# A change to a kernel

A Trainium2 kernel in Tile. Each change is traced through the code before it is run; then its result is given, and at the end why.

## The inputs

From the reference program:

~~~python
D_MODEL = 1024
BATCH = 1
SEQ = 512
DEPTH = 2
N_A = DEPTH // 2
N_B = DEPTH - N_A
RET_HEADS = 4
RET_QK_DIM = D_MODEL // RET_HEADS
RET_V_DIM = 2 * RET_QK_DIM
RET_V_TOTAL = RET_HEADS * RET_V_DIM
RET_CHUNK = 128
A_IN_WIDTH = 2 * D_MODEL + 2 * RET_V_TOTAL
SWA_HEAD_DIM = 64
SWA_Q_HEADS = D_MODEL // SWA_HEAD_DIM
SWA_KV_HEADS = SWA_Q_HEADS // 8
SWA_GROUP = SWA_Q_HEADS // SWA_KV_HEADS
SWA_Q_WIDTH = SWA_Q_HEADS * SWA_HEAD_DIM
KV_WIDTH = SWA_KV_HEADS * SWA_HEAD_DIM
WINDOW = 128
BLOCK = 128
REL_BUCKETS = 32
REL_MAX_DIST = 128
EPS = 1e-6
DEPTH_2 = 1
D_MIX = D_MODEL
MLA_HEADS = 4
MLA_NOPE = 128
MLA_ROPE = 64
MLA_QK = MLA_NOPE + MLA_ROPE
MLA_V = 128
MLA_Q_LORA = 384
MLA_KV_LORA = 256
DIFF_HEADS = 4
DIFF_DQK = 64
DIFF_DV = 2 * DIFF_DQK
IN_MLA = MLA_Q_LORA + MLA_KV_LORA + MLA_ROPE
IN_DIFF_Q = DIFF_HEADS * 2 * DIFF_DQK
IN_DIFF_V = DIFF_HEADS * DIFF_DV
IN_COLS = IN_MLA + 2 * IN_DIFF_Q + IN_DIFF_V
ROPE_THETA = 10000.0
Q_BLOCK = 128
RMS_EPS = 1e-6
def setup_inputs(seed=0):
    out = dict(first_inputs(seed))
    for name, value in second_inputs(seed + 1).items():
        if name != "x":
            out[name + "_2"] = value
    return out
def setup_inputs(seed=0):
    import zlib
    import numpy as np
    out = dict(_drawn_inputs(seed))
    spreads = {}
    factors = {'kv_norm_g': 8.0,
     'k_norm_g': 8.0,
     'b_norm_g': 8.0,
     'b_q_norm_g': 8.0,
     'b_sinks': 6.701,
     'ada_b_2': 4.533,
     'norm1_g_2': 8.0,
     'mla_q_lat_g_2': 22.472,
     'mla_w_q_up_2': 5.953,
     'mla_kv_lat_g_2': 24.598,
     'mla_w_kv_up_2': 3.583,
     'mla_q_g_2': 25.12,
     'mla_k_g_2': 8.0,
     'diff_q_g_2': 64.0,
     'diff_k_g_2': 64.0,
     'diff_lq1_2': 64.0,
     'diff_lk1_2': 64.0,
     'diff_lq2_2': 200.0,
     'diff_lk2_2': 8.0,
     'diff_subln_g_2': 200.0,
     'norm2_g_2': 8.0,
     'peer_w_q_2': 3.006,
     'peer_sub_keys_2': 3.026,
     'peer_u_2': 3.343,
     'peer_v_2': 3.0}
    for name, (base, spread) in spreads.items():
        noise = np.random.default_rng([zlib.crc32(name.encode()), seed]).standard_normal(out[name].shape)
        drawn = base * np.exp(spread * noise) if base else spread * noise
        out[name] = __import__('jax').numpy.asarray(drawn.astype(out[name].dtype))
    for name, factor in factors.items():
        out[name] = (out[name] * factor).astype(out[name].dtype)
    return out
~~~

## The kernel

This version passes the check below. Parts that the changes do not touch are left out, as marked.

~~~python
import itertools
import math
from contextlib import ExitStack
import numpy as np
import concourse.bass as bass
import concourse.tile as tile
from concourse import mybir
from concourse._compat import with_exitstack
from concourse.masks import make_identity
F32 = mybir.dt.float32
F32R = mybir.dt.float32r
BF16 = mybir.dt.bfloat16
I32 = mybir.dt.int32
U32 = mybir.dt.uint32
AF = mybir.ActivationFunctionType
OP = mybir.AluOpType
AX = mybir.AxisListType
P = 128
S = 512
NT = S // P
D = 1024
KT = D // P
ND = NT - 1
W2 = 2 * P
NEG = -1.0e30
EPS = 1e-6
def consts():
    f = np.float32
    out = {}
    ang = (1.0 / (f(10000.0) ** np.linspace(0.0, 1.0, 128, dtype=f))).astype(f)
    pos = np.arange(S, dtype=f)
    a = (pos[None, :] * ang[:, None]).astype(f).astype(np.float64)
    out["xcos"] = np.cos(a).astype(f)
    out["xsin"] = np.sin(a).astype(f)
    gam = 1.0 - 2.0 ** (-5.0 - np.arange(4, dtype=np.float64))
    diff = np.arange(S)[None, :] - np.arange(P)[:, None]
    dec = np.where(diff[:, None, :] >= 0, gam[None, :, None] ** np.maximum(diff, 0)[:, None, :], 0.0) / 16.0
    out["dec"] = dec.astype(f)
    half = 32
    inv = (1.0 / (f(10000.0) ** (np.arange(half, dtype=f) / f(half)))).astype(f)
    a = (np.arange(S, dtype=f)[:, None] * inv[None, :]).astype(f).astype(np.float64)
    out["rcos"] = np.cos(a).astype(f)
    out["rsin"] = np.sin(a).astype(f)
    d = np.arange(384) - 127
    dd = np.maximum(d, 0)
    big = 16 + (np.log(np.maximum(dd, 1).astype(f) / f(16)) / f(math.log(128 / 16)) * f(16)).astype(np.int32)
    bucket = np.where(dd < 16, dd, np.minimum(big, 31))
    oh = np.zeros((64, 384), f)
    ok = (d >= 0) & (d < 128)
    for u in range(384):
        if ok[u]:
            oh[bucket[u], u] = 1.0
        else:
# ... lines 54 to 60 stand in the diff
@with_exitstack
def tile_kernel(ctx: ExitStack, tc: tile.TileContext, I: dict, out: bass.AP):
    nc = tc.nc
    RIGHT = "right"
    cst = ctx.enter_context(tc.tile_pool(name="cst", bufs=1))
    xp = ctx.enter_context(tc.tile_pool(name="xp", bufs=1))
    sm = ctx.enter_context(tc.tile_pool(name="sm", bufs=4))
    dr = ctx.enter_context(tc.tile_pool(name="dr", bufs=1, space=bass.MemoryType.DRAM))
    ac = ctx.enter_context(ExitStack())
    wp = ac.enter_context(tc.tile_pool(name="wp", bufs=1))
    act = ac.enter_context(tc.tile_pool(name="act", bufs=1))
    ps_ = ctx.enter_context(ExitStack())
    pm_ = ctx.enter_context(ExitStack())
    ptp = ps_.enter_context(tc.tile_pool(name="ptp", bufs=2, space=bass.MemoryType.PSUM))
    pmm = pm_.enter_context(tc.tile_pool(name="pmm", bufs=3, space=bass.MemoryType.PSUM, side="right"))
    patt = ps_.enter_context(tc.tile_pool(name="patt", bufs=3, space=bass.MemoryType.PSUM))
    uid = [0]
    def nm(s):
        uid[0] += 1
        return f"{s}_{uid[0]}"
    def mm(o, l, r, a, b):
        return nc.tensor.matmul(o, l, r, start=a, stop=b).ins
    def tp(o, s):
        nc.tensor.transpose(o, s, ident)
    x_sb = cst.tile([P, NT, D], F32, name="x_sb")
# ... lines 86 to 100 left out
    def split(hi, lo, src, scale=None):
# ... lines 102 to 107 left out
    def wload(parts, nk, n, scale=None, pairs=False):
# ... lines 109 to 121 left out
        for k0, kn, raw in raws:
            for k2 in range(0, kn, kp):
# ... lines 124 to 127 left out
                src = raw[:, k2:k2 + k2n, :]
# ... lines 129 to 144 left out
        ps = pmm.tile([P, 512], F32, tag="mm", name=nm("mm"))
# ... lines 146 to 153 left out
        ps = pmm.tile([P, 512], F32, tag="mm", name=nm("mm"))
# ... lines 155 to 170 left out
        ps = ptp.tile([P, 4, P], F32, tag="tp", name=nm("tp"))
# ... lines 172 to 174 left out
    def to_T(src, n, th, tl, t, k0=0):
# ... lines 176 to 184 left out
    def junk(n=D):
        return act.tile([P, D], F32, tag="junk", name=nm("junk"), bufs=4)[:, :n]
# ... lines 187 to 190 left out
    def bcast_row(ap, n, tag, bufs=1, pool=None, eng=None):
# ... lines 192 to 219 left out
        ps = patt.tile([P, 512], F32, tag="att", name=nm("att"))
# ... lines 221 to 241 left out
    with ExitStack() as sa:
        pa = sa.enter_context(tc.tile_pool(name="pa", bufs=1))
# ... lines 244 to 247 left out
        ga = bcast_row(I["a_norm_g"][0], D, "rtmp", pool=pa, eng=nc.sync)
# ... lines 249 to 316 left out
            ps = patt.tile([P, 512], F32, tag="att", name=nm("att"))
# ... lines 318 to 362 left out
        def a_g(h):
            sg = pa.tile([P, NT, 512], F32, tag="sg", name=nm("sg"))
# ... lines 365 to 375 left out
                ps = patt.tile([P, 512], F32, tag="att", name=nm("att"))
# ... lines 377 to 393 left out
        for h in range(4):
# ... lines 395 to 406 left out
            sg = a_g(h)
# ... lines 408 to 411 left out
            for i in range(NT):
                ps = patt.tile([P, 512], F32, tag="att", name=nm("att"))
                for j in range(i + 1):
                    c = slice((i - j) * P, (i - j + 1) * P)
                    mm(ps, pl[j][:, c], vh[:, j, :], j == 0, False)
                    mm(ps, ph[j][:, c], vl[:, j, :], False, False)
                    mm(ps, ph[j][:, c], vh[:, j, :], False, j == i)
                ss = sm.tile([P, 8], F32, tag="ss", name=nm("ss"))
                nc.scalar.activation(junk(512), ps, AF.Square, accum_out=ss[:, 0:1])
                r = rstd(ss[:, 0:1], 1, 1.0 / 512)
                og = junk(512)
                nc.vector.scalar_tensor_tensor(og, ps, r[:, 0:1], sg[:, i, :], op0=OP.mult, op1=OP.mult)
# ... lines 424 to 426 left out
                for c in range(2):
                    ps = gemm_tok(oh, ol, wo[c], 512, 0)
                    xs = x_sb[:, i, c * 512:(c + 1) * 512]
                    nc.vector.tensor_tensor(xs, ps, xs, op=OP.add)
                if h == 3:
                    if i == 0:
                        xh, xl = new_xT()
                    else:
                        norm_b(i - 1, xh, xl)
        norm_b(NT - 1, xh, xl)
# ... lines 437 to 442 stand in the diff
        kT = [pb.tile([P, S], F32, name=f"skT{g}") for g in range(2)]
        vsb = pb.tile([P, NT, P], F32, name="vsb")
        for t in range(NT):
            ps = gemm_tok(xh, xl, ks, 256, t)
            sq = junk(128)
# ... lines 448 to 451 left out
            nc.scalar.copy(vsb[:, t, :], ps[:, 128:256])
            r = rstd(ss[:, 0:2], 2, 1.0 / 64)
            kn = junk(256).rearrange("p (g e d) -> p g e d", g=2, e=2)
            for g in range(2):
                nc.vector.tensor_scalar(kn[:, g], ps[:, g * 64:g * 64 + 64].unsqueeze(1).to_broadcast([P, 2, 64]),
                                        r[:, g:g + 1], None, op0=OP.mult)
            pt = transposes([kn[:, g].rearrange("p a b -> p (a b)") for g in range(2)])
            for g in range(2):
                nc.scalar.activation(kT[g][:, t * P:(t + 1) * P], pt[:, g, :], AF.Copy, scale=gqk[:, 0:1])
        def b_gate(g):
            sg = pb.tile([P, NT, 512], F32, tag="sgb", name=nm("sgb"), bufs=1)
            ks = wchunk([(Wb[:, D + g * 512:D + (g + 1) * 512], 0)], KT, 512, gbs)
            for t in range(NT):
                ps = gemm_tok(xh, xl, ks, 512, t)
                nc.scalar.activation(sg[:, t, :], ps, AF.Silu)
                yield sg
        def b_q(g):
            bt = pb.tile([P, 8, 256], F32, tag="bt", name=nm("bt"), bufs=1)
            nc.sync.dma_start(bt, bass.AP(tensor=e0.tensor, offset=e0.offset + g * 8 * 384,
                                          ap=[[1, P], [384, 8], [1, 256]]))
            qT = pb.tile([P, 4, S], F32, tag="sqT", name=nm("sqT"), bufs=1)
            ssp = patt.tile([P, NT, 8], F32, tag="att", name=nm("att"))
            ks = wchunk([(Wb[:, g * 512:(g + 1) * 512], 0)], KT, 512, gbs)
            for b in range(4):
                ps = gemm_T(xh, xl, ks, b * P)
                nc.scalar.copy(qT[:, b, :], ps)
                sq = pb.tile([P, 512], F32, tag="sq", name=nm("sq"), bufs=2)
# ... lines 479 to 487 left out
        def b_scores(g, t, hf, bt, qT, rq):
# ... lines 489 to 491 left out
            sc = pb.tile([P, 4, 256], F32, tag="sc", name=nm("sc"), bufs=4)
            pse = [patt.tile([P, 2, 256], F32, tag="att", name=nm("att")) for _ in range(2)]
# ... lines 494 to 507 left out
            ng = sm.tile([P, 4], F32, tag="n8", name=nm("n8"))
# ... lines 509 to 551 left out
        units = [(t, hf) for t in range(NT) for hf in range(2)]
        AH = 3
        for g in range(2):
            qs = b_q(g)
            sc, ogs, ohs = {}, {}, {}
            with tc.manual_schedule(engines={mybir.EngineType.PE}):
                gate = b_gate(g)
                next(gate)
                for n in range(AH):
                    sc[n] = b_scores(g, *units[n], *qs)
                    sg = next(gate)
# ... lines 563 to 568 left out
                        po = pmm.tile([P, 8, 64], F32, tag="mm", name=nm("po"))
# ... lines 570 to 580 left out
    with ExitStack() as sc_:
        pc = sc_.enter_context(tc.tile_pool(name="pc", bufs=1, reuse_waits="tile"))
# ... lines 583 to 591 left out
        pcf = first_.enter_context(tc.tile_pool(name="pcf", bufs=1, reuse_waits="tile"))
# ... lines 593 to 598 left out
        cg_ = ExitStack()
        pt_ = cg_.enter_context(tc.tile_pool(name="pt_", bufs=1, side=RIGHT, reuse_waits="tile"))
        tabs = {}
        def rope(dst, src, name, t, n):
            if name not in tabs:
# ... lines 604 to 606 left out
                sg_ = pt_.tile([P, NT, 64], F32, tag="sg" + which, name="sg_" + name)
# ... lines 608 to 614 left out
            cg, sg_ = tabs[name]
            tmp = junk(n * 64).rearrange("p (a b) -> p a b", b=64)
            def tb(x, a, b):
# ... lines 618 to 623 left out
        pq = pq_.enter_context(tc.tile_pool(name="pq", bufs=3, side=RIGHT, reuse_waits="tile"))
# ... lines 625 to 652 left out
            sp = patt.tile([P, NT, nb], F32, tag="att", name=nm("att"))
# ... lines 654 to 666 left out
        def q_up():
            for c in range(2):
                ks = wchunk([(I["mla_w_q_up_2"][0][:, c * 384:(c + 1) * 384], 0)], 3, 384, [gql[:, k:k + 1] for k in range(3)])
                for t in range(NT):
# ... lines 671 to 673 left out
                    nc.scalar.activation(q_.rearrange("p a b -> p (a b)"), ps[:, :384], AF.Copy, scale=rl[:, t:t + 1])
# ... lines 675 to 677 left out
                    nc.vector.tensor_reduce(ss[:, 0:2], sq[:, :, 0:128], axis=AX.X, op=OP.add)
                    nc.vector.tensor_reduce(ss[:, 2:4], sq[:, :, 128:192], axis=AX.X, op=OP.add)
# ... lines 680 to 682 left out
                    nc.vector.tensor_tensor(qn[:, 0:2, :], q_[:, :, 0:128], r[:, 0:2].unsqueeze(2).to_broadcast([P, 2, P]), op=OP.mult)
                    qp = q_[:, :, 128:192]
                    nc.vector.tensor_tensor(qp, qp, r[:, 2:4].unsqueeze(2).to_broadcast([P, 2, 64]), op=OP.mult)
# ... lines 686 to 688 left out
                    nc.scalar.copy(qnT[t // 2][:, 2 * c:2 * c + 2, tl], pt[:, 0:2])
                    nc.scalar.copy(qpT[t // 2][:, c, tl], pt[:, 2])
                    yield
        qu = q_up()
        for _ in range(3):
            next(qu)
        both = pc.tile([P, 4, S], F32R, tag="kdT", name="lkv")
        rk = latent("kv", 384, 2, both[:, 0:2, :], both[:, 2:4, :])
        for _ in qu:
            pass
        vm = pc.tile([P, NT, 4, P], F32, tag="vm", name="vm")
        knT = pc.tile([P, 4, S], F32, tag="knT", name="knT")
        def d_qk(name, c0, dst):
            ks = wchunk([(Wi[:, c0:c0 + 512], 0)], KT, 512)
            for t in range(NT):
                ps = gemm_tok(xh, xl, ks, 512, t)
                qn = normed(ps.rearrange("p (a b) -> p a b", b=64), 8)
                ro = (pq.tile([P, 512], F32, tag="ro", name=nm("ro"), bufs=2).rearrange("p (a b) -> p a b", b=64)
                      if name == "dq" else scr(512, 64))
                rope(ro, qn, name, t, 8)
                yield
# ... lines 710 to 716 stand in the diff
                yield
        dq = d_qk("dq", 704, lambda t: qdT[t // 2][:, :, t % 2 * P:t % 2 * P + P])
        for c in range(2):
            ks = wchunk([(I["mla_w_kv_up_2"][0][:, c * 512:(c + 1) * 512], 0)], 2, 512, [gkl[:, k:k + 1] for k in range(2)])
            for t in range(NT):
                ts = slice(t * P, (t + 1) * P)
                ps = gemm_tok(both[:, 0:2, :], both[:, 2:4, :], ks, 512, t)
                pv = ps.rearrange("p (h e d) -> p h e d", h=2, e=2)
                kr = scr(256, P)
                nc.scalar.activation(kr, pv[:, :, 0, :], AF.Copy, scale=rk[:, t:t + 1])
                nc.scalar.activation(vm[:, t, 2 * c:2 * c + 2, :], pv[:, :, 1, :], AF.Copy, scale=rk[:, t:t + 1])
# ... lines 728 to 730 left out
                nc.vector.tensor_reduce(ss[:, 0:2], sq, axis=AX.X, op=OP.add)
                r = rstd(ss[:, :2], 2, 1.0 / 128)
                nc.vector.tensor_tensor(kr, kr, r[:, 0:2].unsqueeze(2).to_broadcast([P, 2, P]), op=OP.mult)
                pt = transposes([kr[:, i, :] for i in range(2)])
                nc.scalar.activation(knT[:, 2 * c:2 * c + 2, ts], pt[:, :2], AF.Copy, scale=gn[:, 0:1])
                next(dq)
# ... lines 737 to 755 stand in the diff
        def c_scores(i, h):
            n = (i + 1) * P
            ts = slice(i * P, (i + 1) * P)
            qs = slice(i % 2 * P, i % 2 * P + P)
            if h < 4:
                rows = slice((h % 2) * 64, (h % 2) * 64 + 64)
                ps = patt.tile([P, 512], F32, tag="att", name=nm("att"))
                mm(ps[:, :n], qnT[i // 2][:, h, qs], knT[:, h, :n], True, False)
                mm(ps[:, :n], qpT[i // 2][rows, h // 2, qs], kpT[rows, :n], False, False)
                mm(ps[:, ts], identb, cmb, False, True)
                return smax(ps, n, qsc)
            pp = []
            for e in range(2):
                rows = slice(e * 64, e * 64 + 64)
                ps = patt.tile([P, 512], F32, tag="att", name=nm("att"))
                mm(ps[:, :n], qdT[i // 2][rows, h - 4, qs], kdT[rows, h - 4, :n], True, False)
                mm(ps[:, ts], identb, cmb, False, True)
                p, l = smax(ps, n, 0.125)
                nc.vector.reciprocal(l, l)
                pp.append((p, l))
            (p1, l1), (p2, l2) = pp
            nc.vector.tensor_tensor(l2, l2, nlam, op=OP.mult)
            nc.scalar.activation(p2[:, :n], p2[:, :n], AF.Copy, scale=l2)
            nc.vector.scalar_tensor_tensor(p1[:, :n], p1[:, :n], l1, p2[:, :n], op0=OP.mult, op1=OP.add)
            return p1, None
        def c_tr(i, p):
            pt = transposes([p[:, j * P:(j + 1) * P] for j in range(i + 1)])
            pT = pr2.tile([P, 4, P], F32, tag="pT", name=nm("pT"), bufs=2)
            nc.scalar.copy(pT[:, :i + 1], pt[:, :i + 1])
            return pT
        def c_pv(i, h, pT, po):
            for j in range(i + 1):
                v = vm[:, j, h, :] if h < 4 else vd[:, j, (h - 4) * P:(h - 3) * P]
                mm(po[:, h % 4, :], pT[:, j, :], v, j == 0, j == i)
        def c_end(i, h, po, rl4):
            mx = junk(512)
            y = mx.rearrange("p (a b) -> p a b", a=4)
            if h == 3:
                nc.vector.tensor_tensor(y, po, rl4.unsqueeze(2).to_broadcast([P, 4, P]), op=OP.mult)
            else:
                sy = 2.0 ** -40
                nc.scalar.activation(y, po, AF.Copy, scale=sy)
                yc = scr(512, P)
                nc.vector.tensor_scalar(yc, y, 2.0 ** 25, -(2.0 ** 25), op0=OP.min, op1=OP.max)
                nc.scalar.activation(yc, yc, AF.Square)
                ss = sm.tile([P, 8], F32, tag="ss", name=nm("ss"))
                nc.vector.tensor_reduce(ss[:, :4], yc, axis=AX.X, op=OP.add)
                mk = sm.tile([P, 4], F32, tag="mk", name=nm("mk"))
                nc.vector.tensor_scalar(mk, ss[:, :4], 2.0 ** 48, None, op0=OP.is_lt)
                r = rstd(ss[:, :4], 4, 1.0 / 128, EPS * sy * sy)
                nc.vector.tensor_tensor(mk, mk, r[:, :4], op=OP.mult)
                nc.vector.tensor_tensor(y, y, mk.unsqueeze(2).to_broadcast([P, 4, P]), op=OP.mult)
# ... lines 808 to 821 stand in the diff
                rls[i] = sm.tile([P, 4], F32, tag="r4", name=nm("r4"))
# ... lines 823 to 834 stand in the diff
            nc.vector.max_index(idx[:, 0:8], vals[:, 0:8], src)
            nc.vector.match_replace(w2, vals[:, 0:8], src, -3.0e38)
            nc.vector.max(vals[:, 8:16], w2)
            nc.vector.max_index(idx[:, 8:16], vals[:, 8:16], w2)
        xd = dr.tile([2, P, D], F32, name="xd")
        h2 = x_sb[:, 0, :]
        svi = x_sb[:, 1, :].rearrange("p (x h a b) -> p x h a b", x=4, h=8, a=2)
# ... lines 842 to 848 stand in the diff
            for c in range(2):
                cs = slice(c * 512, (c + 1) * 512)
                ks = wchunk([(I["w_out_2"][0][:, cs], 0)], KT, 512, [None] * 4 + [gsub[:, 0:1]] * 4)
                for t in ts:
                    ps = gemm_tok(oh, ol, ks, 512, t)
                    tmp = junk(512)
                    nc.vector.tensor_tensor(tmp, ps, g1b[:, cs], op=OP.mult)
                    nc.vector.tensor_tensor(x_sb[:, t, cs], x_sb[:, t, cs], tmp, op=OP.add)
                    if c == 1:
# ... lines 858 to 860 left out
                        xn = h2 if t == 0 else junk()
                        nc.vector.scalar_tensor_tensor(xn, x_sb[:, t, :], r[:, 0:1], gsh[:, 0, :], op0=OP.mult, op1=OP.mult)
                        nc.vector.tensor_tensor(xn, xn, gsh[:, 1, :], op=OP.add)
                        xns.append(xn)
# ... lines 865 to 867 left out
        def r_scores(hp, ts, qT, sk, s, pool):
            ps = patt.tile([P, 2, P], F32, tag="att", name=nm("att"))
            for i in range(2):
                mm(ps[:, i, :], qT[:, i * P:(i + 1) * P], sk, True, True)
            nc.scalar.copy(s, ps)
            for i, t in enumerate(ts):
                top16(sv[t][:, hp // 2, hp % 2, :], si[t][:, hp // 2, hp % 2, :], s[:, i, :], P, pool)
        rq = {}
        def router(hp):
            pool = rq["pool"]
            if hp < 16:
                if hp % 4 == 0:
                    rq["sk", hp // 4] = pool.tile([P, 4, P], F32, tag="skT", name=nm("skT"), bufs=2)
                    nc.sync.dma_start(rq["sk", hp // 4], I["peer_sub_T"][:, hp:hp + 4, :])
                if hp % 2 == 0:
                    rq["ks"] = wchunk([(I["peer_w_q_2"][0][:, hp * P:(hp + 2) * P], 0)], KT, 256)
                ps = pmm.tile([P, 512], F32, tag="mm", name=nm("mm"))
                gemm_half(ps, oh, ol, rq["ks"], hp % 2 * P, 0)
                rq[hp] = pool.tile([P, W2], F32, tag="pqT", name=nm("pqT"), bufs=2)
                nc.scalar.copy(rq[hp], ps[:, :W2])
            if hp:
# ... lines 889 to 943 stand in the diff
    pk = ctx.enter_context(tc.tile_pool(name="pk", bufs=1, side=RIGHT, reuse_waits="tile"))
    ei = pk.tile([P, P], I32, name="ei")
    gs0 = pk.tile([P, P], F32, name="gs0")
# ... lines 947 to 965 stand in the diff
    def hilo():
        return (wp.tile([P, D], F32R, tag="hi", name=nm("hi"), bufs=4),
                wp.tile([P, D], F32R, tag="lo", name=nm("lo"), bufs=4))
    uq = {}
    uraw = {}
    UO = list(range(LA, P)) + list(range(LA))
    def UL(j, eng):
        if j not in uraw:
            js = [UO[UO.index(j) + i] for i in range(2) if UO.index(j) + i < P]
            raw = raw8()
            if len(js) > 1 and js[1] == j + 1:
                nc.sync.dma_start(raw, I["peer_u_T"][j:j + 2].rearrange("a p f -> p a f"))
            else:
                for i, jj in enumerate(js):
                    nc.sync.dma_start(raw[:, i, :], I["peer_u_T"][jj])
            for i, jj in enumerate(js):
                uraw[jj] = raw[:, i, :]
        raw = uraw.pop(j)
        uh, ul = hilo()
        nc.scalar.copy(uh, raw)
        nh = 2 if eng is nc.gpsimd else 1
        for e in range(nh):
            es = slice(e * D // nh, (e + 1) * D // nh)
# ... lines 989 to 991 left out
    def UM(j):
        uh, ul = uq.pop(("hl", j))
        ps = ptp.tile([P, 512], F32, tag="tp", name=nm("pa"))
        for k in range(KT):
            mm(ps[:, :TD], ul[:, k, :], xh[:, k, P:], k == 0, False)
            mm(ps[:, :TD], uh[:, k, :], xl[:, k, P:], False, False)
            mm(ps[:, :TD], uh[:, k, :], xh[:, k, P:], False, k == KT - 1)
        if j >= LA:
            ga = gsp.tile([P, TD], F32, tag="gsp", name=nm("gsp"), bufs=2)
        else:
            ga = gap.tile([P, TD], F32, tag="ga", name=nm("ga"))
        nc.scalar.activation(ga, ps[:, :TD], AF.Gelu)
        if j >= LA:
            nc.sync.dma_start(Ad[j - LA], ga)
        else:
            uq[j] = ga
    pm_.close()
    ph = ctx.enter_context(tc.tile_pool(name="ph", bufs=1, space=bass.MemoryType.PSUM, side=RIGHT, reuse_waits="tile"))
    hy = ph.tile([P, D], F32, tag="hy", name="hy")
    for e in range(2):
        nc.scalar.copy(hy[:, e * 512:(e + 1) * 512], h2[:, e * 512:(e + 1) * 512])
    gr = ctx.enter_context(tc.tile_pool(name="gr", bufs=NGR, reuse_waits="tile"))
    gap = ctx.enter_context(tc.tile_pool(name="gap", bufs=LA + 1, reuse_waits="tile"))
    gsp_ = ctx.enter_context(ExitStack())
    gsp = gsp_.enter_context(tc.tile_pool(name="gsp", bufs=1, reuse_waits="tile"))
    pg_ = ctx.enter_context(ExitStack())
    pg = pg_.enter_context(tc.tile_pool(name="pg", bufs=1, reuse_waits="tile"))
    PAIRS = [(0, 1, 16), (1, 2, 8), (2, 3, 5), (3, 4, 4), (4, 5, 3), (5, 8, 2), (8, 16, 1)]
    def finalize(t):
        cand = pg.tile([P, 8, 50], F32, tag="cand", name=nm("cand"))
        c0 = 0
        for a0, a1, nb in PAIRS:
            n = (a1 - a0) * nb
            nc.vector.tensor_tensor(cand[:, :, c0:c0 + n].rearrange("p h (a b) -> p h a b", b=nb),
                                    sv[t][:, :, 0, a0:a1].unsqueeze(3).to_broadcast([P, 8, a1 - a0, nb]),
# ... lines 1027 to 1033 stand in the diff
            top16(g3[:, h, :], fp[:, h * 16:(h + 1) * 16], cand[:, h, :], 50, prs)
            yield
        mx = sm.tile([P, 8], F32, tag="m8", name=nm("m8"))
        nc.vector.tensor_copy(mx, g3[:, :, 0])
        nc.vector.tensor_tensor(g3, g3, mx.unsqueeze(2).to_broadcast([P, 8, 16]), op=OP.subtract)
        nc.scalar.activation(g3, g3, AF.Exp)
        l = sm.tile([P, 8], F32, tag="l8", name=nm("l8"))
        nc.vector.tensor_reduce(l, g3, axis=AX.X, op=OP.add)
        nc.vector.reciprocal(l, l)
        nc.vector.tensor_tensor(g3, g3, l.unsqueeze(2).to_broadcast([P, 8, 16]), op=OP.mult)
        yield
# ... lines 1045 to 1047 left out
        pos = pg.tile([P, P], F32, tag="pos", name=nm("pos"))
        nc.vector.tensor_copy(pos, fp)
# ... lines 1050 to 1052 left out
        d2 = pg.tile([P, 16], F32, tag="d2", name=nm("d2"))
        nc.vector.tensor_tensor(d2[:, 1:], io16[:, 1, 1:], io16[:, 1, :15], op=OP.subtract)
        nc.vector.tensor_scalar(d2[:, 0:1], d2[:, 1:2], 0.0, None, op0=OP.mult)
        nc.vector.scalar_tensor_tensor(dl, d2.unsqueeze(1).to_broadcast([P, 8, 16]), 128.0, dl, op0=OP.mult, op1=OP.add)
        yield
        def look(dst, key, ref, op, tab):
            for hf in range(2):
                e = pg.tile([P, D], F32, tag="lk", name=nm("lk"))
                e3 = e.rearrange("p (a b) -> p a b", b=16)
# ... lines 1062 to 1068 stand in the diff
        i1 = pg.tile([P, P], F32, tag="i1", name=nm("i1"))
        yield from look(i1, pos, io16[:, 1, :], OP.is_ge, dl)
        st = fp.bitcast(I32)
        nc.vector.tensor_copy(st, i1)
        nc.vector.tensor_scalar(st, st, 7, None, op0=OP.logical_shift_right)
        i2 = pg.tile([P, P], F32, tag="i2", name=nm("i2"))
        stf = i2
        nc.vector.tensor_copy(stf, st)
        nc.vector.scalar_tensor_tensor(i1, stf, -128.0, i1, op0=OP.mult, op1=OP.add)
        nc.vector.tensor_tensor(pos, pos, stf, op=OP.subtract)
        yield from look(i2, pos, io16[:, 0, :], OP.is_equal, sif[:, :, 1, :])
        if t == 0:
# ... lines 1081 to 1112 stand in the diff
        which, j = n // P, n % P
        nc.gpsimd.indirect_dma_start(out=r, out_offset=None, in_=I["peer_u_2" if which == 0 else "peer_v_2"][0],
                                     in_offset=bass.IndirectOffsetOnAxis(ap=ei[:, j:j + 1], axis=0))
        rows[n] = r
    def weigh(n):
        nonlocal hy
        r = rows.pop(n)
# ... lines 1120 to 1123 left out
        if j == 0:
            hy = ph.tile([P, D], F32, tag="hy", name="y0")
            nc.scalar.activation(acoef, acoef, AF.Gelu)
            nc.vector.tensor_tensor(acoef, acoef, gs0, op=OP.mult)
            nc.vector.tensor_scalar(hy, r, acoef[:, 0:1], None, op0=OP.mult)
        else:
            nc.vector.scalar_tensor_tensor(hy, r, acoef[:, j:j + 1], hy, op0=OP.mult, op1=OP.add)
    ng = 0
    todo = []
    def gathers(n, pool_ins=None, dve_ins=None):
        nonlocal ng, todo
        done = []
        with ExitStack() as es:
            if pool_ins is not None:
                es.enter_context(tc.issue_after(pool_ins))
            while ng < min(2 * P, int(n)):
                gather(ng)
                done.append(ng)
                ng += 1
        with ExitStack() as es:
            if dve_ins is not None:
                es.enter_context(tc.issue_after(dve_ins))
# ... lines 1146 to 1159 stand in the diff
                              I["peer_v_2"][0, j * P:(j + 2) * P, :].rearrange("(a p) d -> p a d", p=P))
    def V_prep(j):
        raw = vq["raw", j // 2][:, j % 2, :]
        vh, vl = hilo()
        nc.scalar.copy(vh, raw)
# ... lines 1165 to 1172 stand in the diff
        return ins.ins, split(ch, cl, ga)
    def V_mm(js, ts):
        for t in ts:
            tt = slice(t * P, (t + 1) * P)
            for hf in range(2):
                ds_ = slice(hf * 512, (hf + 1) * 512)
                for j in js:
                    vh, vl, ch, cl = vq[j]
                    mm(acc[t][hf], cl[:, tt], vh[:, ds_], j == 0, False)
                    mm(acc[t][hf], ch[:, tt], vl[:, ds_], False, False)
                    mm(acc[t][hf], ch[:, tt], vh[:, ds_], False, j == P - 1)
    NU = P
    nl = 0
    nu = 0
    def u_prep(eng):
        nonlocal nl
        if nl < NU:
            nl += 1
            return UL(UO[nl - 1], eng)
    def u_mm():
        nonlocal nu
# ... lines 1194 to 1199 stand in the diff
    def w_prep(hp):
        h, p = hp // 2, hp % 2
        if p == 0:
            wq[h] = raw8(256)
# ... lines 1204 to 1206 left out
        src = wq[h][:, :, p * P:(p + 1) * P]
        nc.scalar.copy(wh, src)
        for e in range(2):
            ks = slice(e * KT // 2, (e + 1) * KT // 2)
            (nc.gpsimd if hp % 2 else nc.vector).tensor_tensor(wl[:, ks], src[:, ks], wh[:, ks].bitcast(F32), op=OP.subtract)
        ws[hp] = [(wh[:, k, :], wl[:, k, :]) for k in range(KT)]
    def r_queries(hp):
        ps = patt.tile([P, 512], F32, tag="att", name=nm("att"))
        gemm_half(ps, xh, xl, ws.pop(hp), 0, 1)
        qTs[hp] = pp.tile([P, W2], F32, tag="pqT", name=nm("pqT"), bufs=2)
        nc.scalar.copy(qTs[hp], ps[:, W2:])
# ... lines 1218 to 1226 stand in the diff
        w_prep(1)
        f0 = finalize(0)
        r_queries(0)
        u_prep(nc.gpsimd)
        for hp in range(16):
# ... lines 1232 to 1235 left out
            r_scores(hp, (2, 3), qTs.pop(hp), skT[hp // 4][:, hp % 4, :],
                     pp.tile([P, 2, P], F32, tag="s", name=nm("s"), bufs=2), prs)
            if hp % 4 == 3 and hp < 15:
                sk_load(hp + 1)
# ... lines 1240 to 1289 stand in the diff
            u_prep(nc.gpsimd)
    gsp_.close()
    ps_.close()
    pacc = ctx.enter_context(tc.tile_pool(name="pacc", bufs=6, space=bass.MemoryType.PSUM, reuse_waits="tile"))
    acc = [[pacc.tile([P, 512], F32, tag="acc", name=nm("acc")) for _ in range(2)] for _ in range(ND)]
    def step(j):
        if j:
            V_load(j)
# ... lines 1298 to 1300 left out
        un = j + LA
        if un < P:
            uq[un] = gap.tile([P, TD], F32, tag="ga", name=nm("ga"))
            nc.scalar.dma_start(uq[un], Ad[un - LA])
        if j < P - 2:
# ... lines 1306 to 1312 stand in the diff
        for j in range(P):
            ins = step(j)
            gathers(NG1 + (2 * P - NG1) * (j + 1) / (P - TG), *ins)
        def finish_rows(t, srcs):
            y = raw8()
# ... lines 1318 to 1322 left out
            for hf in range(2):
                ds_ = slice(hf * 512, (hf + 1) * 512)
                nc.vector.tensor_tensor(y[:, ds_], srcs[hf], g2b[:, ds_], op=OP.mult)
                nc.vector.tensor_tensor(y[:, ds_], y[:, ds_], x[:, ds_], op=OP.add)
# ... lines 1327 to 1330 left out
        for t in range(ND):
# ... lines 1332 to 1338 left out
def layouts(inputs):
    u = np.asarray(inputs["peer_u_2"])[0].reshape(P, P, KT, P)
    return {
        "peer_u_T": u.transpose(0, 3, 2, 1).reshape(P, P, D),
        "peer_sub_T": np.asarray(inputs["peer_sub_keys_2"])[0].transpose(3, 0, 1, 2).reshape(P, 16, P),
        "ada_b_cols": np.asarray(inputs["ada_b_2"])[0].reshape(48, P).T,
# ... lines 1345 to 1360 left out
~~~

## The check

Each version is built for the chip and then run in the instruction-level simulator with its race detector on. The run must end, and the outputs must be finite and agree with the reference within bounds. A version can fail by a data race, a semaphore race, a deadlock, NaN or inf, wrong values, a read of memory that it has not written, or a refusal by the build. The simulator fills memory that was never written with NaN and refuses most reads of bytes that still belong to an earlier tile. Tile gives a tile its slot at its first write; tiles of one tag take their slots in the order in which the code first writes them, while other ready work may be reordered; a deadlock over slots is found when the kernel is built.

## Change 1, to the kernel above

~~~diff
--- before.py
+++ after.py
@@ -54,7 +54,7 @@
             oh[32, u] = NEG
     out["oneh"] = oh
     out["cmask"] = np.where(np.arange(P)[None, :] <= np.arange(P)[:, None], 0.0, NEG).astype(f)
-    out["iota"] = np.broadcast_to(np.arange(P, dtype=f), (P, P)).copy()
+    out["row"] = np.arange(P, dtype=f)[:, None].copy()
     starts = np.cumsum([0] + [16 // (a + 1) for a in range(15)])
     out["iota16"] = np.broadcast_to(np.stack([np.arange(16), starts]).astype(f), (P, 2, 16)).copy()
     return out
@@ -437,6 +437,13 @@
     with ExitStack() as sb:
         pb = sb.enter_context(tc.tile_pool(name="pb", bufs=1, reuse_waits="tile"))
         Wb = I["b_w_in"][0]
+        zero = pb.tile([P, P], F32, name="zero")
+        nc.gpsimd.memset(zero, 0.0)
+        Gd = {t: dr.tile([P * P * P, 1], F32, name=f"Gd{t}") for t in range(1, NT)}
+        for t in Gd:
+            for q in range(4):
+                nc.gpsimd.dma_start(Gd[t].rearrange("(p f) o -> p (f o)", p=P)[:, q * 4096:(q + 1) * 4096]
+                                    .rearrange("p (a b) -> p a b", b=P), zero.unsqueeze(1).to_broadcast([P, 32, P]))
         Wo = I["b_w_out"][0]
         gbs = [gb[:, k:k + 1] for k in range(KT)]
         ks = w_kv
@@ -710,7 +717,7 @@
                 def turn(t=t, rf=ro.rearrange("p a b -> p (a b)")):
                     pt = transposes([rf[:, i * P:(i + 1) * P] for i in range(4)])
                     nc.scalar.copy(dst(t), pt)
-                if name == "dk" and t >= NT - 2:
+                if name == "dk":
                     dk_late.append(turn)
                     continue
                 turn()
@@ -737,19 +744,14 @@
         kdT = pc.tile([P, 4, S], F32, tag="kdT", name="kdT")
         dk_late = []
         dk = d_qk("dk", 1216, lambda t: kdT[:, :, t * P:(t + 1) * P])
-        for _ in range(4):
-            next(dk)
         pq_.close()
         pr2 = cg_.enter_context(tc.tile_pool(name="pr2", bufs=1, side=RIGHT, reuse_waits="tile"))
         qsc = 192.0 ** -0.5
-        short_ = ExitStack()
-        long_ = ExitStack()
-        prp = short_.enter_context(tc.tile_pool(name="prs_", bufs=8, side=RIGHT, reuse_waits="tile"))
         def smax(ps, n, scale):
             m = sm.tile([P, 1], F32, tag="m1", name=nm("m1"))
             nc.vector.tensor_reduce(m, ps[:, :n], axis=AX.X, op=OP.max)
             nc.vector.tensor_scalar(m, m, -scale, None, op0=OP.mult)
-            p = prp.tile([P, S if n > W2 else W2], F32, tag="pr", name=nm("pr"))
+            p = pr2.tile([P, S], F32, tag="pr", name=nm("pr"), bufs=6)
             l = sm.tile([P, 1], F32, tag="l1", name=nm("l1"))
             nc.scalar.activation(p[:, :n], ps[:, :n], AF.Exp, bias=m, scale=scale, accum_out=l)
             return p, l
@@ -808,14 +810,19 @@
             return lambda: to_T(mx, 4, oh, ol, i, h // 4 * 4)
         AH = 3
         sc, pos, rls, late = {}, {}, {}, {}
-        first = [(i, 4 * k + h) for k in range(2) for h in range(4) for i in (0, 1)]
-        second = [(i, 4 * k + h) for k in range(2) for h in range(4) for i in (2, 3)]
-        def unit(units, n, ahead=True):
-            i, h = units[n]
-            p, l = sc.pop((i, h))
+        latent_ = [(i, h) for h in range(4) for i in (0, 1)]
+        mixed = [u for h in range(4) for u in ((0, 4 + h), (2, h))] + [(1, 4 + h) for h in range(4)]
+        second = [(3, h) for h in range(4)] + [(i, 4 + h) for i in (2, 3) for h in range(4)]
+        order = latent_ + mixed + second
+        def scores(n):
+            if n < len(order):
+                sc[n] = c_scores(*order[n])
+        def unit(n, ahead=True):
+            i, h = order[n]
+            p, l = sc.pop(n)
             pT = c_tr(i, p)
-            if ahead and n + AH < len(units):
-                sc[units[n + AH]] = c_scores(*units[n + AH])
+            if ahead:
+                scores(n + AH)
             if h % 4 == 0:
                 pos[i] = pmm.tile([P, 4, P], F32, tag="mm", name=nm("mm"))
             if h == 0:
@@ -823,12 +830,10 @@
             if h < 4:
                 nc.vector.reciprocal(rls[i][:, h:h + 1], l)
             c_pv(i, h, pT, pos[i])
-        def unit_end(units, n):
-            i, h = units[n]
             if h % 4 == 3:
-                late[n + (1 if h == 3 else 2)] = c_end(i, h, pos[i], rls.get(i))
-            if n in late:
-                late.pop(n)()
+                late.setdefault(n + (1 if h == 3 else 2), []).append(c_end(i, h, pos[i], rls.get(i)))
+            for f in late.pop(n, []):
+                f()
         def top16(vals, idx, src, n, pool):
             w2 = pool.tile([P, P], F32, tag="tk", name=nm("tk"), bufs=2)[:, :n]
             nc.vector.max(vals[:, 0:8], src)
@@ -842,7 +847,7 @@
         sv = [svi[:, t] for t in range(2)]
         si = [svi[:, 2 + t].bitcast(U32) for t in range(2)]
         def w_out(ts, pool, fill):
-            g1b = pool.tile([P, D], F32, name=nm("g1b"))
+            g1b = junk()
             nc.sync.dma_start(g1b, modd[2].partition_broadcast(P))
             gsh = mod_gain(I["norm2_g_2"][0], 3, 4, pool.tile([P, 2 * D], F32, name=nm("gsh2")))
             xns = []
@@ -889,55 +894,54 @@
                 h = hp - 1
                 r_scores(h, (0, 1), rq.pop(h), rq["sk", h // 4][:, h % 4, :],
                          pool.tile([P, 2, P], F32, tag="s", name=nm("s"), bufs=2), pool)
+        S0 = len(latent_) + len(mixed)
         def fill_first():
-            for n in range(3):
-                unit(second, n)
-                unit_end(second, n)
+            for n in range(S0, S0 + 3):
+                unit(n)
         def fill_second():
             for hp in range(14, 17):
                 router(hp)
         with tc.manual_schedule(engines={mybir.EngineType.PE}):
             next(dk)
             for n in range(AH):
-                sc[first[n]] = c_scores(*first[n])
-            next(dk)
-            for n in range(len(first)):
-                unit(first, n)
-                if n in (1, 3):
+                scores(n)
+            for n in range(S0):
+                unit(n)
+                if n in (0, 2, 4):
+                    next(dk)
+                if n in (1, 3, 5, 6):
                     dk_late.pop(0)()
-                if n == 2:
+                if n == 5:
                     for _ in dk:
                         pass
                     oh, ol = new_xT()
-                unit_end(first, n)
-            short_.close()
             first_.close()
-            prp = long_.enter_context(tc.tile_pool(name="prl", bufs=5, side=RIGHT, reuse_waits="tile"))
-            for n in range(AH):
-                sc[second[n]] = c_scores(*second[n])
             for n in sorted(late):
-                late.pop(n)()
+                for f in late.pop(n):
+                    f()
             with ExitStack() as es:
                 w_out((0, 1), es.enter_context(tc.tile_pool(name="pw0", bufs=1, reuse_waits="tile")), fill_first)
             pe_ = ExitStack()
             rq["pool"] = pe_.enter_context(tc.tile_pool(name="pe0", bufs=1, reuse_waits="tile"))
-            for n in range(3, len(second)):
-                unit(second, n)
-                router(n - 3)
-                unit_end(second, n)
-            long_.close()
-            router(13)
+            hp = 0
+            for n in range(S0 + 3, len(order)):
+                unit(n)
+                for _ in range(2 if n % 2 else 1):
+                    router(hp)
+                    hp += 1
+            cg_.close()
+            while hp < 14:
+                router(hp)
+                hp += 1
             for n in sorted(late):
-                late.pop(n)()
+                for f in late.pop(n):
+                    f()
             with ExitStack() as es:
                 w_out((2, 3), es.enter_context(tc.tile_pool(name="pw1", bufs=1, side=RIGHT, reuse_waits="tile")), fill_second)
             pe_.close()
-        cg_.close()
         xh, xl = oh, ol
     TD = ND * P
-    TB = 32
-    NB = TD // TB
-    LA = 14
+    LA = 26
     NGR = 4
     NSP = P - LA
     ac.close()
@@ -947,19 +951,18 @@
     acoef = pk.tile([P, P], F32, name="acoef")
     pr_ = ctx.enter_context(ExitStack())
     pr = pr_.enter_context(tc.tile_pool(name="pr", bufs=1, side=RIGHT, reuse_waits="tile"))
-    iTa = pr.tile([P, 3 * ND * P], F32, name="iTa")
-    iT = [iTa[:, t * 3 * P:(t + 1) * 3 * P].rearrange("p (a b) -> p a b", a=3) for t in range(ND)]
-    io = pr.tile([P, P], F32, name="io")
+    sa_ = {t: pr.tile([P, P], I32, name=f"sa{t}") for t in range(1, NT)}
+    sg_ = {t: pr.tile([P, P], F32, name=f"sg{t}") for t in range(1, NT)}
+    row = pr.tile([P, 1], F32, name="row")
     prs_ = ctx.enter_context(ExitStack())
     prs = prs_.enter_context(tc.tile_pool(name="prs", bufs=1, side=RIGHT, reuse_waits="tile"))
     sv += [prs.tile([P, 8, 2, 16], F32, name=f"sv{t}") for t in (2, 3)]
     si += [prs.tile([P, 8, 2, 16], U32, name=f"si{t}") for t in (2, 3)]
     io16 = prs.tile([P, 2, 16], F32, name="io16")
     nc.scalar.dma_start(io16, I["iota16"])
-    nc.scalar.dma_start(io, I["iota"])
+    nc.scalar.dma_start(row, I["row"])
     wp = ctx.enter_context(tc.tile_pool(name="wp2", bufs=1, reuse_waits="tile"))
     act = wp
-    Gd = dr.tile([NB, P, P * TB], F32, name="Gd")
     Ad = dr.tile([NSP, P, TD], F32, name="Ad")
     def raw8(n=D):
         return wp.tile([P, 2 * D], F32, tag="raw", name=nm("raw"), bufs=4).rearrange("p (a b) -> p a b", b=n)
@@ -1027,7 +1030,7 @@
                                     sv[t][:, :, 1, 0:nb].unsqueeze(2).to_broadcast([P, 8, a1 - a0, nb]), op=OP.add)
             c0 += n
         yield
-        g = gs0 if t == 0 else pg.tile([P, P], F32, tag="g", name=nm("g"))
+        g = sg_[t] if t else gs0
         fp = pg.tile([P, P], U32, tag="fp", name=nm("fp"))
         g3 = g.rearrange("p (a b) -> p a b", a=8)
         for h in range(8):
@@ -1062,7 +1065,7 @@
                 nc.vector.tensor_tensor(e3, key[:, hf * 64:hf * 64 + 64].unsqueeze(2).to_broadcast([P, 64, 16]),
                                         ref.unsqueeze(1).to_broadcast([P, 64, 16]), op=op)
                 e4 = e.rearrange("p (h a b) -> p h a b", h=4, b=16)
-                (nc.vector if t == 1 else nc.gpsimd).tensor_tensor(e4, e4, tab[:, hf * 4:hf * 4 + 4, :].unsqueeze(2).to_broadcast([P, 4, 16, 16]),
+                (nc.vector if t else nc.gpsimd).tensor_tensor(e4, e4, tab[:, hf * 4:hf * 4 + 4, :].unsqueeze(2).to_broadcast([P, 4, 16, 16]),
                                         op=OP.mult)
                 yield
                 nc.vector.tensor_reduce(dst[:, hf * 64:hf * 64 + 64], e3, axis=AX.X, op=OP.add)
@@ -1081,32 +1084,12 @@
             nc.vector.scalar_tensor_tensor(i1, i1, 128.0, i2, op0=OP.mult, op1=OP.add)
             nc.vector.tensor_copy(ei, i1)
             return
-        for _ in range(3):
-            yield
-        ps = patt.tile([P, 4, P], F32, tag="att", name=nm("att"))
-        for i, src in enumerate((i2, i1, g)):
-            tp(ps[:, i, :], src)
-        nc.scalar.copy(iT[t - 1], ps[:, 0:3, :])
-    def one_hots(n):
-        src, tk = iT[n * 4 // P], n * 4 % P
-        LR = junk().rearrange("p (e t n) -> p e t n", e=2, t=4)
-        nc.vector.tensor_tensor(LR, io.unsqueeze(1).unsqueeze(1).to_broadcast([P, 2, 4, P]),
-                                src[:, 0:2, tk:tk + 4].unsqueeze(3).to_broadcast([P, 2, 4, P]), op=OP.is_equal)
-        for i in range(4):
-            nc.scalar.activation(LR[:, 1, i], LR[:, 1, i], AF.Copy, scale=src[:, 2, tk + i:tk + i + 1])
-        return LR
-    stg = []
-    def dense_gates(n, LR):
-        tb, q = n // (TB // 4), n % (TB // 4)
-        if q == 0:
-            stg[:] = [raw8(TB) for _ in range(2)]
-        ps = patt.tile([P, 4, P], F32, tag="att", name=nm("att"))
-        for i in range(4):
-            mm(ps[:, i, :], LR[:, 0, i, :], LR[:, 1, i, :], True, True)
-        for e in range(2):
-            nc.scalar.copy(stg[e][:, :, q * 4:q * 4 + 4], ps.rearrange("p t i -> p i t")[:, e * 64:e * 64 + 64, :])
-            if q == TB // 4 - 1:
-                nc.sync.dma_start(Gd[tb, :, e * 64 * TB:(e + 1) * 64 * TB], stg[e].rearrange("p i t -> p (i t)"))
+        nc.vector.scalar_tensor_tensor(pos, i2, 128.0, i1, op0=OP.mult, op1=OP.add)
+        nc.vector.tensor_scalar(pos, pos, 128.0, row[:, 0:1], op0=OP.mult, op1=OP.add)
+        nc.vector.tensor_copy(sa_[t], pos)
+    def scatter(t, j):
+        nc.gpsimd.indirect_dma_start(out=Gd[t], out_offset=bass.IndirectOffsetOnAxis(ap=sa_[t][:, j:j + 1], axis=0),
+                                     in_=sg_[t][:, j:j + 1], in_offset=None, compute_op=OP.add)
     rows = {}
     def gather(n):
         r = gr.tile([P, D], F32, tag="gr", name=nm("gr"))
@@ -1146,14 +1129,13 @@
             for n in todo:
                 weigh(n)
         todo = done
-    Gv = Gd.rearrange("b p f -> p b f")
+    Gv = {t: Gd[t].rearrange("(p f) o -> p (f o)", p=P) for t in Gd}
     vq = {}
-    def G_load(j, b0, b1):
-        nc.scalar.dma_start(vq["G", j // 4][:, b0:b1, :], Gv[:, b0:b1, j * TB:(j + 4) * TB])
     def V_load(j):
         if j % 4 == 0:
-            vq["G", j // 4] = pv.tile([P, NB, 4 * TB], F32, tag="G", name=nm("G"), bufs=2)
-            G_load(j, 0, NB if j else NB - 1)
+            vq["G", j // 4] = pv.tile([P, ND, 4 * P], F32, tag="G", name=nm("G"), bufs=2)
+            for t in range(ND):
+                nc.scalar.dma_start(vq["G", j // 4][:, t, :], Gv[t + 1][:, j * P:(j + 4) * P])
         if j % 2 == 0:
             vq["raw", j // 2] = raw8()
             nc.sync.dma_start(vq["raw", j // 2],
@@ -1165,8 +1147,8 @@
         ins = nc.vector.tensor_tensor(vl, raw, vh.bitcast(F32), op=OP.subtract)
         ga = uq.pop(j)
         c = j % 4
-        nc.vector.tensor_tensor(ga.rearrange("p (b t) -> p b t", b=NB), ga.rearrange("p (b t) -> p b t", b=NB),
-                                vq["G", j // 4][:, :, c * TB:(c + 1) * TB], op=OP.mult)
+        ga3 = ga.rearrange("p (b t) -> p b t", b=ND)
+        nc.vector.tensor_tensor(ga3, ga3, vq["G", j // 4][:, :, c * P:(c + 1) * P], op=OP.mult)
         ch = pv.tile([P, TD], F32R, tag="ch", name=nm("ch"), bufs=2)
         cl = pv.tile([P, TD], F32R, tag="cl", name=nm("cl"), bufs=2)
         vq[j] = vh, vl, ch, cl
@@ -1194,6 +1176,7 @@
         if nu < nl:
             UM(UO[nu])
             nu += 1
+    pv = None
     pp_ = ExitStack()
     pp = pp_.enter_context(tc.tile_pool(name="pp", bufs=1, side=RIGHT, reuse_waits="tile"))
     wq, ws, qTs, skT = {}, {}, {}, {}
@@ -1218,9 +1201,18 @@
     def sk_load(hp):
         skT[hp // 4] = pp.tile([P, 4, P], F32, tag="skT", name=nm("skT"), bufs=1)
         nc.sync.dma_start(skT[hp // 4], I["peer_sub_T"][:, hp:hp + 4, :])
-    UE = 8
-    NQ = TD // 4
-    QB, AQ, NG1 = 30, 4, 150
+    UE = 6
+    NG1, SL = 140, 106
+    ns = {t: 0 for t in range(1, NT)}
+    ready = []
+    def scatters(n):
+        for _ in range(n):
+            left = [t for t in ready if ns[t] < P]
+            if not left:
+                return
+            t = min(left, key=lambda t: ns[t])
+            scatter(t, ns[t])
+            ns[t] += 1
     with tc.manual_schedule(engines={mybir.EngineType.PE, mybir.EngineType.DVE}):
         sk_load(0)
         w_prep(0)
@@ -1240,50 +1232,30 @@
             next(f0, None)
             if hp % 2:
                 u_mm()
-                u_prep(nc.gpsimd if hp % 4 == 1 else nc.vector)
+                u_prep(nc.gpsimd)
         for _ in f0:
             pass
         pp_.close()
-        f1 = finalize(1)
-        for _ in range(2):
-            u_prep(nc.gpsimd)
-        for k in range(9):
-            next(f1, None)
-            next(f1, None)
-            gathers(k)
+        u_prep(nc.gpsimd)
+        u_prep(nc.vector)
+        fq = [finalize(t) for t in range(1, NT)]
+        g0, u0 = ng, nu
+        while nu < NU - UE:
+            k = nu - u0
             u_mm()
-            u_prep(nc.vector if k % 3 == 2 else nc.gpsimd)
-        for _ in f1:
-            pass
-        lr = {n: one_hots(n) for n in range(AQ)}
-        fq = itertools.chain(finalize(2), finalize(3))
-        NF, nf = 15 + 3, 0
-        u0 = nu
-        g0 = ng
-        for n in range(NQ):
-            if n + AQ < NQ:
-                if (n + AQ) * 4 % P == 0:
-                    while nf < (n + AQ) * 4 // P * NF + 1:
-                        next(fq, 0)
-                        nf += 1
-                lr[n + AQ] = one_hots(n + AQ)
-            want = n * NF / QB
-            while nf < want and nf < 2 * NF + 3:
-                next(fq, 0)
-                nf += 1
-            while (NU - UE - u0) * (n + 1) // NQ > nu - u0:
-                u_mm()
-                u_prep(nc.vector if nl % 2 else nc.gpsimd)
-            gathers(g0 + (NG1 - g0) * (n + 1) / NQ)
-            if n == NQ - 2:
-                for _ in fq:
-                    pass
+            u_prep(nc.gpsimd if fq and k % 2 else nc.vector)
+            if fq and next(fq[0], 0) == 0:
+                fq.pop(0)
+                ready.append(NT - 1 - len(fq))
+            gathers(g0 + (NG1 - g0) * (k + 1) / (NU - UE - u0))
+            todo_ = sum(P - ns[t] for t in ns)
+            scatters(-(-todo_ // max(1, SL - k)) if len(ready) > 1 else 2)
+            if not fq and pv is None:
                 pg_.close()
                 prs_.close()
                 pv = ctx.enter_context(tc.tile_pool(name="pv", bufs=1, side=RIGHT, reuse_waits="tile"))
-                V_load(0)
-            dense_gates(n, lr.pop(n))
-        G_load(0, NB - 1, NB)
+        scatters(3 * P)
+        V_load(0)
         v0 = V_prep(0)
         while nu < NU:
             u_mm()
@@ -1306,7 +1278,7 @@
             V_mm([j], range(ND))
             del vq[j]
         return pool, dve
-    g2b = junk()
+    g2b = pv.tile([P, D], F32, name="g2b")
     nc.sync.dma_start(g2b, modd[5].partition_broadcast(P))
     TG = 5
     with tc.manual_schedule(engines={mybir.EngineType.PE}):
~~~

### Trace

1. Hunks in order.
   - consts: `iota` becomes `row` [128,1].
   - Stage b: `zero` tile, and three DRAM tensors `Gd[1..3]` of 2097152 floats, zeroed from the Pool queue.
   - `d_qk`: all four `dk` turns are deferred.
   - `smax` takes `pr` from `pr2`, 6 bufs.
   - Unit order `latent_ + mixed + second`; `late` holds lists.
   - `w_out`: `g1b = junk()`.
   - Driver loop, router pacing, earlier `cg_.close()`.
   - LA 14→26; `pr` holds `sa_`, `sg_`, `row`.
   - `finalize` ends in an index; `scatter` replaces `one_hots` and `dense_gates`.
   - `V_load` and `V_prep` take the new G layout.
   - A new U loop with `scatters`; `g2b` moves to `pv`.

2. Zeroing. `Gd[t].rearrange("(p f) o -> p (f o)", p=P)` is [128,16384]. The slices q·4096, q=0..3, end at 16384, and the source is [128,32,128], which is 4096 per partition. Every byte is written. `pb` closes later, and the release of `zero` waits on its readers. Does the first scatter meet unfinished zeros? Both write the same DRAM tile `Gd[t]`, so Tile records a write-after-write on it. Closed.

3. Deferred turns. For `dk` each t yields once, after `rope`. The driver's first `next(dk)` ropes t=0.
   - n=0 appends turn0 and ropes t=1; n=1 pops turn0.
   - n=2 appends turn1 and ropes t=2; n=3 pops turn1.
   - n=4 appends turn2 and ropes t=3; n=5 pops turn2, exhausts `dk` (turn3 appended) and makes `oh, ol`.
   - n=6 pops turn3.

   No pop finds an empty list. At most two `scr` results are held, as with the old t=2,3 pair. For `dk`, `normed` and `rope` now always run after `pq_.close()`; the old driver also ran t=2 and t=3 after that close, so they do not need `pq`.

4. Is `kdT` read before it is written? `len(latent_)`=8, `mixed`=8+4=12, S0=20, `second`=12, total 32. The first h≥4 unit is order[8]=(0,4); its scores run in unit(5) and read columns 0:128, from turn0 at n=1. order[16]=(1,4) is scored in unit(13), after turn1. (2,4) at index 24 and (3,4) at 28 come after turn3. `kdT` shares its tag with `both`, whose last readers precede it. Closed.

5. Is `oh` used before assignment? The first `c_end` is n=6, (0,3), which goes to late[7], after n=5. n=14, (0,7), and n=15, (2,3), both land on late[16]; the list keeps both. (1,7) at n=19 goes to 21 and is flushed before `w_out((0,1))`. (3,3) at 23→24, (2,7) at 27→29, (3,7) at 31→33 is flushed. Closed.

6. PSUM. At n=8..15 `pos[0]` and `pos[2]` are both open, two of three `mm` slots, leaving one for other gemms. n=16 opens `pos[1]`; n=20 opens `pos[3]`, held until 23. Never three open.

7. `pr` slots. In unit(n), n+1 and n+2 are pending, the new one takes two if h≥4, and p of n is read by transposes issued earlier on PE: at most five of six. `l1` has 4 bufs: at unit(5), l5, l6, l7 plus two for (0,4) makes five. Does this lock? l5 is released by `nc.vector.reciprocal(rls[i]..., l)`, which needs only l5, and DVE is not under the manual schedule here, so it can issue ahead. unit(21) is alike. No cycle.

8. `first_.close()` comes after S0. Every i=0,1 unit lies below 20, so the only q tiles the later ones read are `qnT[1]`, `qpT[1]` and `qdT[1]`. Routers: n=23..31 give 2 on five odd n and 1 on four even n, so 14. hp=14 and `fill_second` does 14..16. `cg_.close()` follows the last unit; the late lambdas touch `mx`, `oh`, `ol`.

9. `g1b` as junk. In `w_out((2,3))` the long holders are `g1b`, xn2 and xn3, three of four slots, with one left for transient tiles. The mod lines and lines 858-860 and 865-867 are not printed.

10. Index arithmetic. pos=(i2·128+i1)·128+row, at most 2097151 < 2^24, exact in fp32 and in the I32 copy. The t=0 path uses expert i1·128+i2, so i1 is high. `Gv[t+1][:, j*P:(j+4)*P]` gives partition i2, column (i1, token). `V_load` takes peer_v rows j·128+p, so j=i1 and p=i2. `V_prep` reads `[:, :, c*P:(c+1)*P]` as [128,3,128], matching `ga` tokens. `row` is loaded by `nc.scalar.dma_start(row, I["row"])` before use.

11. Accumulating scatter. It is issued from Pool, where the Trainium skill places accumulate. Within one DMA the indices differ, since row differs per partition, so its warning about repeats does not apply. Two DMAs j and j' of one token may hit one address (two heads picking one expert). The skill says an unordered accumulate loses additions and the queue does not order them. Does something order them? Both name `Gd[t]` as output, and Tile tracks write-after-write and inserts the semaphore wait. Closed.

12. Scatter counts. `next(fq[0], 0) == 0` is true only on exhaustion, as the yields give None; then `ready` gets 3-2=1, then 2, then 3. `sa_[t]` and `sg_[t]` are complete by then. The rate ceil(todo/(106-k)) becomes everything at k=105. Taking eight printed `u_mm` calls, u0=8 and the loop has 114 trips; `scatters(3 * P)` drains any rest before `V_load(0)`. `pv` opens once `fq` is empty, after roughly 48 trips, before `V_load`. `nl` stays ahead of `nu`, so the loop advances.

13. `gap`: 27 bufs; 0..25 resident and the 27th is j=26 at step 0. UO starts at 26, so pairs stay even, and `Ad[j - LA]` spans 102. V_prep(0) holds one of four `hi`/`lo` slots while three rotate.

14. Space. `gap` grows by 12·1536=18432 B, `g2b` adds 4096, `pr` falls by about 2 KiB. One printed use of junk after `act = wp` (`one_hots`) and another (`g2b`) are gone; if no unseen line uses it, `wp2` loses 16384 B. The total cannot be formed, since `cst` is left out.

15. Weighing. No step reached a failure. The riskiest new access is the accumulating scatter on a repeated address, closed by the `out=Gd[t]` dependency. The residual risk is space from LA=26. The forecast is that the version passes.

Verdict before the run: it passes the check (chance of passing: 73 in 100).

### Result

The version passed the check. It also gave the right result on a Trainium2 chip.

## Why change 1 passed

A near version read memory that it had not written, or went out of bounds:

~~~text
RuntimeError: Attempt to read data for sbuf tensor xTl_1395_7035 (id: 1085) accessed memory that's potentially conflicting with
  - xTl_1002_5296 (line 183, id: 760)
~~~

From that version to this one:

~~~diff
--- before.py
+++ after.py
@@ -832,7 +832,7 @@
             c_pv(i, h, pT, pos[i])
             if h % 4 == 3:
-                late[n + (1 if h == 3 else 2)] = c_end(i, h, pos[i], rls.get(i))
-            if n in late:
-                late.pop(n)()
+                late.setdefault(n + (1 if h == 3 else 2), []).append(c_end(i, h, pos[i], rls.get(i)))
+            for f in late.pop(n, []):
+                f()
         def top16(vals, idx, src, n, pool):
             w2 = pool.tile([P, P], F32, tag="tk", name=nm("tk"), bufs=2)[:, :n]
@@ -918,5 +918,6 @@
             first_.close()
             for n in sorted(late):
-                late.pop(n)()
+                for f in late.pop(n):
+                    f()
             with ExitStack() as es:
                 w_out((0, 1), es.enter_context(tc.tile_pool(name="pw0", bufs=1, reuse_waits="tile")), fill_first)
@@ -934,5 +935,6 @@
                 hp += 1
             for n in sorted(late):
-                late.pop(n)()
+                for f in late.pop(n):
+                    f()
             with ExitStack() as es:
                 w_out((2, 3), es.enter_context(tc.tile_pool(name="pw1", bufs=1, side=RIGHT, reuse_waits="tile")), fill_second)
@@ -940,5 +942,5 @@
         xh, xl = oh, ol
     TD = ND * P
-    LA = 14
+    LA = 26
     NGR = 4
     NSP = P - LA
~~~

The easiest place to break is the deferred write of `oh, ol`. `mixed` places (0,7) at n=14 and (2,3) at n=15. By `n + (1 if h == 3 else 2)` both `to_T` callbacks get key 16. `late.setdefault(...).append(...)` keeps both, and `for f in late.pop(n, [])` runs both at n=16, before `w_out((0, 1), ...)` reads the tiles.

The near version wrote `late[n + ...] = c_end(...)`, so (2,3) replaced the callback of (0,7). Before the gemm in `w_out`, that callback alone fills k-slices 4 to 7 of token tile 0. The gemm in `w_out` for t=0 then reads bytes that the new tile never got. The message fits: a read of `xTl_1395_7035` met bytes still held by `xTl_1002_5296`. `new_xT` is not printed, so that this is `ol` is likely, not shown. The two flush loops follow from the lists. `LA` also differs, but it is set and first used after both `w_out` calls. The rule, from the code, is that a dictionary assignment on an existing key drops the old callback; the rule that refuses the read is the check's own.

Repeated scatter addresses hold through the one tile named in `out=Gd[t]`; the run is consistent with that ordering.

The trace in hindsight. The forecast was right. Step 5 decided it: keys 16 and 16 for n=14 and n=15, and "the list keeps both", exactly the near version's fault.

Step 6 is false in "At n=8..15 `pos[0]` and `pos[2]` are both open": `pos[0]` runs 8 to 14 and `pos[2]` opens at 9, so both are open for 9 to 14. The bound of two still holds.

The other counts recompute: 14 routers, 114 trips, 48 trips, 18432 B.

Steps 9, 12 and 14 leaned on left-out lines. The result settles the space doubt of step 14 and the `l1` slot doubt of step 7, since the build went through. It is also consistent with step 11's ordering, in the simulator and in the chip run.

To carry over. When a change reorders units whose follow-up work is deferred under a computed key, list every key and check whether two units share one. If they do, check that the container keeps both callbacks before the first read of what they write.
